# A change to a kernel

A Trainium2 kernel in Tile. Each change is traced through the code before it is run; then its result is given, and at the end why.

## The inputs

From the reference program:

~~~python
D_MODEL = 1024
BATCH = 1
SEQ = 2048
DEPTH = 1
D_MIX = D_MODEL
ATT_HEADS = 8
HEAD_DIM = 64
D_ATT = ATT_HEADS * HEAD_DIM
D_CONV = D_MIX - D_ATT
DILATED_PATTERNS = ((128, 1), (512, 4), (2048, 16))
ROPE_THETA = 500000.0
ROT_DIM = HEAD_DIM // 4
CONV_WIDTH = 31
N_MEM = 256
XATT_HEADS = 4
XATT_HEAD_DIM = D_MODEL // XATT_HEADS
D_FF = 4 * D_MODEL
D_IN = 3 * D_ATT + 2 * D_CONV
EPS = 1e-6
NEG_INF = -1e30
kernel_name = "hybrid_dilated_swa_conformer_encoder"
_drawn_inputs = setup_inputs
def setup_inputs(seed: int = 0) -> dict:
    key = jax.random.key(seed)
    ks = jax.random.split(key, 20)
    f32 = jnp.float32
    def w(k, shape, fan_in):
        return jax.random.normal(k, shape, f32) * (fan_in ** -0.5)
    def gain(k, shape):
        return 1.0 + 0.02 * jax.random.normal(k, shape, f32)
    return {
        "x": jax.random.normal(ks[0], (BATCH, SEQ, D_MODEL), f32),
        "mem": jax.random.normal(ks[1], (BATCH, N_MEM, D_MODEL), f32),
        "norm_mix_g": gain(ks[2], (DEPTH, D_MODEL)),
        "w_in": w(ks[3], (DEPTH, D_MODEL, D_IN), D_MODEL),
        "conv_w": w(ks[4], (DEPTH, CONV_WIDTH, D_CONV), CONV_WIDTH),
        "conv_b": 0.02 * jax.random.normal(ks[5], (DEPTH, D_CONV), f32),
        "conv_ln_g": gain(ks[6], (DEPTH, D_CONV)),
        "conv_ln_b": 0.02 * jax.random.normal(ks[7], (DEPTH, D_CONV), f32),
        "w_out": w(ks[8], (DEPTH, D_MIX, D_MODEL), D_MIX),
        "norm_x_g": gain(ks[9], (DEPTH, D_MODEL)),
        "norm_mem_g": gain(ks[10], (DEPTH, D_MODEL)),
        "w_xq": w(ks[11], (DEPTH, D_MODEL, D_MODEL), D_MODEL),
        "w_xk": w(ks[12], (DEPTH, D_MODEL, D_MODEL), D_MODEL),
        "w_xv": w(ks[13], (DEPTH, D_MODEL, D_MODEL), D_MODEL),
        "w_xo": w(ks[14], (DEPTH, D_MODEL, D_MODEL), D_MODEL),
        "norm_mlp_g": gain(ks[15], (DEPTH, D_MODEL)),
        "w_up": w(ks[16], (DEPTH, D_MODEL, D_FF), D_MODEL),
        "w_down": w(ks[17], (DEPTH, D_FF, D_MODEL), D_FF),
        "norm_final_g": gain(ks[18], (D_MODEL,)),
    }
def setup_inputs(seed=0):
    import zlib
    import numpy as np
    out = dict(_drawn_inputs(seed))
    spreads = {}
    factors = {'norm_mix_g': 5.658,
     'conv_b': 3.518,
     'conv_ln_g': 5.356,
     'conv_ln_b': 6.51,
     'norm_x_g': 8.0,
     'norm_mem_g': 8.0,
     'norm_mlp_g': 9.89,
     'norm_final_g': 8.463}
    for name, (base, spread) in spreads.items():
        noise = np.random.default_rng([zlib.crc32(name.encode()), seed]).standard_normal(out[name].shape)
        drawn = base * np.exp(spread * noise) if base else spread * noise
        out[name] = __import__('jax').numpy.asarray(drawn.astype(out[name].dtype))
    for name, factor in factors.items():
        out[name] = (out[name] * factor).astype(out[name].dtype)
    return out
~~~

## The kernel

This version passes the check below. Parts that the changes do not touch are left out, as marked.

~~~python
import math
from contextlib import ExitStack
from itertools import chain, islice
import numpy as np
import concourse.bass as bass
from concourse import mybir
from concourse.masks import make_identity
F32 = mybir.dt.float32
F32R = mybir.dt.float32r
F16 = mybir.dt.float16
BF16 = mybir.dt.bfloat16
I32 = mybir.dt.int32
# ... lines 13 to 18 left out
S = 2048
# ... lines 20 to 26 left out
XH = 4
# ... lines 28 to 31 left out
NG = S // 512
# ... lines 33 to 40 left out
def hybrid_layer(ctx, tc, A, out):
    nc = tc.nc
    ACT, DVE, POOL, PE = nc.scalar, nc.vector, nc.gpsimd, nc.tensor
# ... lines 44 to 52 left out
    psp = pool("psp", PSUM)
    banks = {"mm": (0, 1, 2), "a": (3, 4), "b": (5, 6), "c": (7,), "mem": "b"}
    turn = {}
    def ps(kind, name, shape=(P, 512), dtype=F32):
        if isinstance(banks[kind], str):
            kind = banks[kind]
        n = turn.get(kind, 0)
        turn[kind] = n + 1
        return psp.tile(list(shape), dtype, tag=f"bank{banks[kind][n % len(banks[kind])]}", name=name)
    last = {}
    def after(stack, *names):
        for nm in names:
            if nm in last:
                stack.enter_context(tc.issue_after(last[nm].ins))
    def pinned(gen, *names):
        while True:
            with ExitStack() as st:
                after(st, *names)
                if next(gen, st) is st:
                    return
            yield
    def weave(main, *sides):
        due = [0.0] * len(sides)
        for _ in main:
            for i, (side, rate) in enumerate(sides):
                due[i] += rate
                while due[i] >= 1:
                    due[i] -= 1
                    next(side, None)
    def drain(*gens):
        for g in gens:
            for _ in g:
                pass
    kscr = dr.tile([2, HD, H, 16, 160], F16, name="kscr")
    qscr = dr.tile([2, HD, H, S], F16, name="qscr")
    vtok = dr.tile([H // 2, 256 + S + 256, 2 * VW], F16, name="vtok")
    uscr = [dr.tile([P, 2080], F32, name=f"uscr{c}") for c in range(4)]
    xscr = [dr.tile([P, S], F32, name=f"xscr{k}") for k in range(KC)]
    cscr = [dr.tile([P, S], F32, name=f"cscr{c}") for c in range(4)]
    oscr = [dr.tile([S, 2 * ROW], F32, name=f"oscr{p}_1") for p in range(4)]
    ofar = [dr.tile([2, S, ROW], F32, name=f"oscr{p}_2") for p in range(4)]
    cath = [dr.tile([P, S], F16, name=f"cath{k}") for k in range(KC)]
    catl = [dr.tile([P, S], F16, name=f"catl{k}") for k in range(KC)]
# ... lines 96 to 99 left out
    ascr = dr.tile([XH // 2, P, KC, 2 * NMEM], F32, name="ascr")
# ... lines 101 to 155 left out
    def gmax2(dst, cols):
# ... lines 157 to 164 left out
        DVE.tensor_reduce(dst, pc[:, 0:n * P].rearrange("p (n m) -> p n m", n=n), axis=AX.X, op=ALU.max)
# ... lines 166 to 199 left out
    def loads_ahead(gens, n=1):
        for g in gens[:n]:
            next(g)
        for i, g in enumerate(gens):
            if i + n < len(gens):
                next(gens[i + n])
            yield
            next(g, None)
    def sums_of(dst, spans, op):
# ... lines 209 to 211 left out
        for i, (a, b) in enumerate(spans):
            DVE.tensor_reduce(dst[i], pc[:, a - lo:b - lo], axis=AX.X, op=op[i])
    def bounds():
        t = bd[:, 32:56]
        c = [t[:, i:i + 1] for i in range(24)]
        with ExitStack() as st:
            after(st, "pe", "dve")
            sums_of((c[0], c[2], c[3], c[4], c[5], c[20]), (UPS, OUTS, AS, BS, XS, DNS), (ALU.max,) + (ALU.add,) * 5)
# ... lines 220 to 222 left out
        with ExitStack() as st:
# ... lines 224 to 226 left out
            TT(c[11], c[9], c[10], op=ALU.add)
# ... lines 228 to 230 left out
            DVE.scalar_tensor_tensor(c[14], c[13], 512.0, c[12], op0=ALU.mult, op1=ALU.add)
            DVE.scalar_tensor_tensor(c[14], c[14], c[2], c[5], op0=ALU.mult, op1=ALU.add)
            DVE.scalar_tensor_tensor(c[14], c[4], 16.0, c[14], op0=ALU.mult, op1=ALU.add)
# ... lines 234 to 251 left out
            after(st, "dve")
            TS(v[:, 0:1], c[19], 1e-30, None, op0=ALU.max)
            POOL.tensor_tensor(v[:, 1:2], v[:, 0:1], mhalf, op=ALU.pow)
            TS(v[:, 2:3], v[:, 1:2], 3.75, None, op0=ALU.mult)
            TT(K_OUT, I_OUT, ITC, op=ALU.mult)
            TT(K_A, I_A, ITX, op=ALU.mult)
            TS(K_B, I_B, 1.0 / 256.0, None, op0=ALU.mult)
            DVE.scalar_tensor_tensor(K_UP, I_UP, v[:, 2:3], ITM, op0=ALU.mult, op1=ALU.mult)
            TT(v[:, 3:4], v[:, 2:3], v[:, 2:3], op=ALU.mult)
            DVE.reciprocal(K_DN, v[:, 3:4])
            TT(K_DN, K_DN, I_DN, op=ALU.mult)
            TS(vcat, vinv, TC, None, op0=ALU.mult)
            TS(gxm[:, 0:8], gv[:, 8:16], TX, None, op0=ALU.mult)
            TS(gxm[:, 8:16], gv[:, 16:24], TM, None, op0=ALU.mult)
            TS(gxm[:, 16:24], gxm[:, 8:16], -1.0, None, op0=ALU.mult)
        yield
    tiles_scaled = {}
    def wscale(raw, key):
        n = tiles_scaled[key] = 4 * len(tiles_scaled)
        q = lp.tile([P, 1024], BF16, tag="wjunk", name="wjunk")
        w = raw.rearrange("p a b -> p (a b)")
        DVE.tensor_tensor_reduce(q, w, w, 1.0, 0.0, ALU.mult, ALU.max, wsc[:, n + 3:n + 4])
        yield
        pow2(wsc[:, n:n + 1], wsc[:, n + 1:n + 2], wsc[:, n + 3:n + 4], 32768.0, "pe", "dve")
        t = wsc[:, n + 1:n + 2]
        DVE.tensor_tensor(t, t, sx[:, 1:2], op=ALU.mult)
        if key[0] == "a":
            c = cw[:, key[1]]
            DVE.tensor_scalar(c, c, t, None, op0=ALU.mult)
        else:
            DVE.tensor_scalar(wsc[:, n + 2:n + 3], t, 0.5 if key[0] == "g" else -0.125, None, op0=ALU.mult)
    def wcol(key, i):
        n = tiles_scaled[key] + i
        return wsc[:, n:n + 1]
    def gain(key, k):
        if key == "mem":
            return gm[:, k:k + 1]
        c = GV[key] + k
        return gv[:, c:c + 1]
    def rstd_col(dst, ss_ps, n, stat):
# ... lines 292 to 303 stand in the diff
    def wsplit2(wp, raw, name, scale, shape=(P, 8, P)):
        return split_to(wp.tile([P, 2, *shape[1:]], F16, tag="ws", name=f"ws_{name}", bufs=2), raw, scale)
    def split_to(t, raw, scale):
        ACT.activation(t[:, 0], raw, AF.Copy, scale=scale)
        last["split"] = DVE.scalar_tensor_tensor(t[:, 1], raw, scale, t[:, 0], op0=ALU.mult, op1=ALU.subtract)
        return t
    def two(t):
        return t[:, 0], t[:, 1]
    def wcols(w, c0, n=P, rows=None):
        v = w.rearrange("(k p) m -> p k m", p=P)
        return v[:, :, c0:c0 + n] if rows is None else v[:, rows[0]:rows[1], c0:c0 + n]
    def mm3(o, lh, ll, rh, rl, first, end, more=False):
        PE.matmul(o, lh, rh, start=first, stop=False, skip_group_check=more)
        PE.matmul(o, lh, rl, start=False, stop=False, skip_group_check=more)
        last["pe"] = PE.matmul(o, ll, rh, start=False, stop=end, skip_group_check=more)
    w_in, w_out = A["w_in"][0], A["w_out"][0]
    w_xq, w_xk, w_xv, w_xo = (A[n][0] for n in ("w_xq", "w_xk", "w_xv", "w_xo"))
    w_up, w_down = A["w_up"][0], A["w_down"][0]
    def conv_load(c, n, alloc):
        u = alloc("u", (P, 542), f"cu{c}_{n}")
        dma(u, uscr[c][:, 512 * n:512 * n + 542])
        return u
    def conv_unit(c, n, alloc, u, kept=None):
        acc = alloc("acc" if kept is None else f"cs{c}", (P, 512), f"cacc{c}_{n}")
        DVE.tensor_scalar(acc, u[:, 0:512], cw[:, c, 0:1], gain("conv_b", c), op0=ALU.mult, op1=ALU.add)
        for t in range(1, CW):
            DVE.scalar_tensor_tensor(acc, u[:, t:t + 512], cw[:, c, t:t + 1], acc, op0=ALU.mult, op1=ALU.add)
            if t % 4 == 0:
                yield
        if kept is None:
            dma(cscr[c][:, 512 * n:512 * (n + 1)], acc)
        else:
            kept.append(acc)
        yield
    def conv_ln(n, alloc, cs=None):
        sl = slice(512 * n, 512 * (n + 1))
        load = cs is None
        cs = cs or []
        for c in range(4 if load else 0):
            t = alloc(f"cs{c}", F32, f"lc{n}_{c}")
# ... lines 344 to 348 left out
        def colsum(key):
            pc = ps("c", f"lps{n}{key}")
            for j in range(4):
                last["pe"] = PE.matmul(pc[:, j:j + 1], sm[:, j * P:(j + 1) * P], ones[:, 0:1], start=True, stop=True)
            return pc[:, 0:4]
        DVE.tensor_tensor(sm, cs[0], cs[1], op=ALU.add)
        DVE.tensor_tensor(sm, sm, cs[2], op=ALU.add)
        DVE.tensor_tensor(sm, sm, cs[3], op=ALU.add)
# ... lines 357 to 362 left out
        for c in range(4):
            DVE.tensor_tensor(cs[c], cs[c], rb, op=ALU.add)
        ACT.activation(sm, cs[0], AF.Square)
        for c in range(1, 4):
            ACT.activation(q, cs[c], AF.Square)
            DVE.tensor_tensor(sm, sm, q, op=ALU.add)
# ... lines 369 to 371 left out
        DVE.tensor_scalar(col[1], colsum("v"), 1.0 / DCONV, EPS, op0=ALU.mult, op1=ALU.add)
        yield
        newton_rsqrt(col[0], col[1], col[2])
# ... lines 375 to 404 left out
    xna.update({n: pool(f"x{n}", stack=early, side="right") for n in (0, 1)})
# ... lines 406 to 411 left out
    def xtiles(n):
        m = 2 if n < 2 else 4
        for i in range(KC // m):
            for part, dst in (("h", XH_), ("l", XL_)):
                j = i if n < 2 else 2 * (n - 2) + i
                t = xpool(part, j, n if n < 2 else 3, f"x{part}{i}_{n}", (P, m, 512), F16)
                for e in range(m):
                    dst[m * i + e, n] = t[:, e]
# ... lines 420 to 426 left out
    def sumsq(sp, t, ss, j, n, dve):
        for e in range(2):
            q = sp.tile([P, 512], BF16, tag="junk", name="junk", bufs=1)
            o = ss[:, n * e + j:n * e + j + 1]
            if dve:
                DVE.tensor_tensor_reduce(q, t[e], t[e], 1.0, 0.0, ALU.mult, ALU.add, o)
            else:
                ACT.activation(q, t[e], AF.Square, accum_out=o)
    def rstd_nat(sp, nat, name):
# ... lines 436 to 440 left out
        DVE.tensor_tensor(ss[:, 0:n], ss[:, 0:n], ss[:, n:2 * n], op=ALU.add)
        if name[0] == "x":
            DVE.tensor_reduce(acc2[:, 72 + int(name[1]):73 + int(name[1])], ss[:, 0:n], axis=AX.X, op=ALU.add)
# ... lines 444 to 475 left out
    def memory(sp):
# ... lines 477 to 502 left out
            raw = (wp if i < 2 else mrw).tile(list(shape), F32, tag="raw", name=f"mraw_{name}", bufs=3 if i < 2 else 2)
# ... lines 504 to 510 left out
        def proj(w, name, th, tl):
            for j in range(KC):
                wh, wl = split(wcols(w, j * P), f"{name}{j}")
                pt = ps("mm", f"p{name}{j}")[:, 0:256]
# ... lines 515 to 535 left out
        th, tl = ttiles("k")
# ... lines 537 to 541 left out
        for h in range(XH):
            wt, wts = wts, []
            for k2 in range(4):
                pt = ps("mm", f"pa{h}{k2}")
                for q in range(2):
                    k = 2 * k2 + q
                    for e in range(2):
                        j = 2 * h + e
                        mm3(pt[:, q * 256:(q + 1) * 256], wt[e][0][:, k, :], wt[e][1][:, k, :],
                            th[j // 4][:, j % 4, :], tl[j // 4][:, j % 4, :], e == 0, e == 1)
                ev = t2(f"ea{h}{k2}")
                DVE.tensor_tensor(ev, pt, rbm.rearrange("p q m -> p (q m)"), op=ALU.mult)
                q_ = sp.tile([P, 512], BF16, tag="junk", name="junk", bufs=1)
                ACT.activation(q_, ev, AF.Square, accum_out=acc2[:, 36 + 4 * h + k2 + 4:37 + 4 * h + k2 + 4])
                dma(ascr[h // 2, :, 2 * k2:2 * k2 + 2, 256 * (h % 2):256 * (h % 2) + 256],
                    ev.rearrange("p (q m) -> p q m", q=2))
                if k2 % 2 == 0 and h < XH - 1:
                    wts.append(turned_w(2 * h + 2 + k2 // 2))
                    yield
            yield
        def rows_w(j):
            return split(w_xo[j * P:(j + 1) * P, :], f"xo{j}", (P, D))
        th, tl = ttiles("v")
        yield from proj(w_xv, "xv", th, tl)
        for j in range(2):
            wts.append(rows_w(j))
            yield
        for h in range(XH):
            wt, wts = wts, []
            for mc in range(2):
                for nh in range(2):
                    pt = ps("mm", f"pb{h}{mc}{nh}")
                    for e in range(2):
                        j = 2 * h + e
                        sl = slice(nh * 512, nh * 512 + 512)
                        ms = slice(mc * P, (mc + 1) * P)
                        mm3(pt, th[j // 4][:, j % 4, ms], tl[j // 4][:, j % 4, ms], wt[e][0][:, sl], wt[e][1][:, sl],
                            e == 0, e == 1)
                    ev = t2(f"eb{h}{mc}{nh}")
                    ACT.activation(ev, pt, AF.Copy, scale=rmem[:, mc:mc + 1])
                    q_ = sp.tile([P, 512], BF16, tag="junk", name="junk", bufs=1)
                    i_ = 56 + 4 * h + 2 * mc + nh
# ... lines 584 to 589 stand in the diff
            yield
    def linear(wh, wl, n):
        pt = ps("mm", "lin")
        drain(linear_steps(pt, wh, wl, n))
        return pt
    def linear_steps(pt, wh, wl, n):
        for k in range(KC):
            a, b = (wh[k], wl[k]) if isinstance(wh, list) else (wh[:, k, :], wl[:, k, :])
            mm3(pt, a, b, XH_[k, n], XL_[k, n], k == 0, k == KC - 1)
            if k < KC - 1:
                yield
    def pipeline(*units, done=0):
        def go(i, n=1):
            for _ in range(n if i < len(units) else 0):
                next(units[i])
        for i, n in enumerate((4, 3, 1)):
            go(i, n - done if i < 2 else n)
        for i, u in enumerate(units):
            go(i + 1)
            go(i + 3)
            for j, _ in enumerate(u):
                if j == 0:
                    go(i + 2)
                yield
            go(i + 2)
    def glu(c, ns, fine=False):
        sig = {}
        def unit(x, c0):
            again = (x, c) in tiles_scaled
            if not again:
                raw = wp.tile([P, 8, P], F32, tag="raw", name=f"raw_{x}{c}{ns[0]}", bufs=3)
                dma(raw, wcols(w_in, c0))
            yield
            if again:
                w = wp.tile([P, 2, 8, P], F16, tag="raw", name=f"wr_{x}{c}{ns[0]}", bufs=3)
                dma(w, gscr[2 * c + (x == "a")])
                yield
            else:
                yield from wscale(raw, (x, c))
            yield
            if not again:
                w = wsplit2(wp, raw, f"{x}{c}{ns[0]}", wcol((x, c), 0))
                dma(gscr[2 * c + (x == "a")], w)
            wh, wl = two(w)
            yield
            for n in ns:
                pt = ps("mm", "lin")
                for _ in linear_steps(pt, wh, wl, n):
                    if fine:
                        yield
                if x == "g":
                    sig[n] = t2(f"sig{c}_{n}")
                    last["act"] = ACT.activation(sig[n], pt, AF.Tanh, scale=wcol((x, c), 2))
                else:
                    u = t2(f"u{c}_{n}")
                    last["dve"] = DVE.scalar_tensor_tensor(u, sig[n], 1.0, pt, op0=ALU.add, op1=ALU.mult)
                    dma(uscr[c][:, 15 + 512 * n:15 + 512 * (n + 1)], u)
                yield
        return unit("g", 3 * DATT + DCONV + c * P), unit("a", 3 * DATT + c * P)
# ... lines 649 to 672 left out
    def lin_v(g, ns, again=False, fine=False):
        raws = []
        for e in range(0 if again else 2):
            raws.append(wp.tile([P, 8, P], F32, tag="raw", name=f"raw_v{g}{e}", bufs=3))
            dma(raws[e], wcols(w_in, 2 * DATT + 256 * g + P * e))
        yield
        if again:
            wv = lbv.tile([P, 2, 8, 256], F16, tag="wv", name=f"wvr{g}")
            dma(wv, vscr)
        yield
        yield
        if not again:
            wv = lbv.tile([P, 2, 8, 256], F16, tag="wv", name=f"wv{g}", bufs=2)
        wh, wl = two(wv)
        for e, raw in enumerate(raws):
            with ExitStack() as st:
                after(st, "pe")
                pc = ps("c", f"vbc{g}{e}")
                bcast_rows(pc, vmul[:, 2 * g + e:2 * g + e + 1], 1)
            DVE.tensor_tensor(raw, raw, pc[:, 0:P].unsqueeze(1).to_broadcast([P, KC, P]), op=ALU.mult)
            es = slice(e * P, (e + 1) * P)
            ACT.copy(wh[:, :, es], raw)
            POOL.tensor_tensor(wl[:, :, es], raw, wh[:, :, es], op=ALU.subtract)
        if not again and ns[-1] < NG - 1:
            dma(vscr, wv)
        yield
        for t in range(4 * ns[0], 4 * ns[-1] + 4):
            n, j = divmod(t, 4)
            pt = ps("mm", f"v{g}_{t}")[:, 0:256]
            for k in range(KC):
                sl = slice(j * P, (j + 1) * P)
                mm3(pt, XH_[k, n][:, sl], XL_[k, n][:, sl], wh[:, k, :], wl[:, k, :], k == 0, k == KC - 1)
                if fine and k % 2 and k < KC - 1:
                    yield
            st = lbv.tile([P, 4, VW], F16, tag="vst", name=f"vst{g}_{t}", bufs=6)
            POOL.memset(st[:, :, HD:HD + 2], 1.0)
            p3 = pt.rearrange("p (h d) -> p h d", d=HD)
            last["act"] = ACT.activation(st[:, :, 0:HD], p3, AF.Copy, scale=1.0 / VT)
            last["dve"] = DVE.scalar_tensor_tensor(st[:, :, HD + 2:VW], p3, 1.0 / VT, st[:, :, 0:HD], op0=ALU.mult,
                                                   op1=ALU.subtract)
            dma(vtok[2 * g:2 * g + 2, 256 + P * t:256 + P * (t + 1)].rearrange("r t e -> t r e"),
                st.rearrange("p (r h) e -> p r (h e)", r=2))
            if fine or t % 2:
                yield
    qkraw = {}
    def qk_load():
# ... lines 719 to 732 left out
        with ExitStack() as st:
# ... lines 734 to 736 left out
            DVE.tensor_reduce(v[:, 0:2], pc[:, 0:8].rearrange("p (a b) -> p a b", a=2), axis=AX.X, op=ALU.add)
# ... lines 738 to 752 left out
    def lin_qk(isq, c):
# ... lines 754 to 758 left out
        if c == 0:
# ... lines 760 to 765 left out
            for n in range(0 if isq else NG):
# ... lines 767 to 782 left out
        for n in range(NG):
            pt = linear(hi, lo, n)
            if c == 0:
# ... lines 786 to 788 left out
                last["dve"] = DVE.tensor_tensor(ct, pt, ropes[n, 0], op=ALU.mult)
                POOL.tensor_tensor(sw, sw, ropes[n, 1], op=ALU.mult)
                POOL.tensor_tensor(ct, ct, sw, op=ALU.add)
# ... lines 792 to 794 left out
            if isq:
                o = lbk.tile([P, 512], F16, tag="qh", name=f"qh_{nm}{n}", bufs=3)
                l = lbk.tile([P, 512], F16, tag="ql", name=f"ql_{nm}{n}", bufs=3)
                last["act"] = ACT.activation(o, src, AF.Copy, scale=ev)
                last["dve"] = DVE.scalar_tensor_tensor(l, src, ev, o, op0=ALU.mult, op1=ALU.subtract)
# ... lines 800 to 802 left out
            else:
                s3 = src.rearrange("p (i r) -> p r i", r=16)
                fh, fl = (t[:, :, PADI + 32 * n:PADI + 32 * n + 32] for t in far)
                last["act"] = ACT.activation(fh, s3, AF.Copy, scale=ev)
                last["dve"] = DVE.scalar_tensor_tensor(fl, s3, ev, fh, op0=ALU.mult, op1=ALU.subtract)
            if n == NG - 1:
                for y, t in enumerate(far):
                    store(kscr[y], t, (slice(0, 16), slice(0, 160)), None if y else nc.scalar)
            yield
    def ln_tiles(pl):
        def alloc(role, dtype, name, shape=(P, 512)):
            if role[:3] == "col":
                return pl.tile(list(shape), F32, tag="cl_" + role, name=name)
            return pl.tile(list(shape), dtype, tag="u", name=name, bufs=2)
        return alloc
    def conv_units(pl, n, cs=(0, 1, 2, 3), ahead=True, kept=None):
        def alloc(role, shape, name):
            return pl.tile(list(shape), F32, tag=role, name=name, bufs=1 if role[:2] == "cs" else 2)
        u = conv_load(cs[0], n, alloc)
        yield
        yield
        for i, c in enumerate(cs):
            nxt = conv_load(cs[i + 1], n, alloc) if ahead and i + 1 < len(cs) else None
            yield from conv_unit(c, n, alloc, u, kept)
            u = nxt or (conv_load(cs[i + 1], n, alloc) if i + 1 < len(cs) else None)
    def conv(pl, n):
        cs = []
        yield from pinned(conv_units(pl, n, kept=cs), "dve")
        yield from pinned(conv_ln(n, ln_tiles(pl), cs), "pe", "act", "dve")
    def both(*gens):
        for _ in zip(*gens):
            yield
        drain(*gens)
    def edges():
        zrow = wp.tile([64, 1, VR], F16, tag="raw", name="zrow", bufs=3)
        DVE.memset(zrow, 0.0)
        zb = zrow.to_broadcast([64, 4, VR])
        for t0 in (0, 256 + S):
            dma(vtok[:, t0:t0 + 256].rearrange("r (q x) e -> q r (x e)", q=64), zb)
        for c in range(4):
            dma(uscr[c][:, 0:15], zero[:, 0:15])
            dma(uscr[c][:, 15 + S:2080], zero[:, 0:17])
    with ExitStack() as st:
        sp = pool("stage", stack=st)
        setup0()
        mg = memory(sp)
        next(mg)
# ... lines 850 to 864 stand in the diff
        weave(islice(steps, 9), (later, 2.2), (qkl, 1.2))
        drain(later, qkl)
    mems.close()
    mems.close()
    edges()
    vsc = vscale()
    scn = pinned(chain(scan(), bounds()), "pe", "act")
    with ExitStack() as st:
        cu = pool("conv0", stack=st)
        conv0 = pinned(conv_units(cu, 0, ahead=False), "dve")
        with ExitStack() as st2:
            lbk = pool("lin_k", stack=st2)
            weave(islice(steps, 2), (vsc, 0.4))
            weave(islice(steps, 32), (vsc, 0.4), (conv0, 0.78), (scn, 1.6))
            drain(vsc)
            next(steps)
        lbv = pool("lin_v", stack=st)
        weave(islice(steps, 3), (scn, 2))
        weave(islice(steps, 5), (conv0, 1.05), (scn, 2))
        frest = [u for c in range(4) for u in glu(c, (2, 3), True)]
        for u in frest[:2] * 2:
            next(u)
        weave(steps, (conv0, 1.05), (scn, 2))
        drain(conv0, scn)
    early.close()
    kq = pool("att_keys", side="right")
    aq = pool("att_q", side="right")
    mask = pool("mask", side="right").tile([P, 6 * 256 + P], F32, name="mask")
    dma(mask, A["masks"])
    wk = pool("att_work", side="right")
    wk.tile([P, 144], F32, name="wpad")
    def att_probs(pat, m, so, dst, mn):
        nk = dst.shape[1]
        last["dve"] = DVE.tensor_tensor_reduce(dst, so, mask[:, 256 * m:256 * m + nk], SCORE, 3e38, ALU.add, ALU.min, mn)
        last["act"] = ACT.activation(dst, dst, AF.Exp, bias=mn, scale=-1.0)
    def att_turn(sm):
        pt = ps("T", "pt", (P, 4, P))
        for j in range(4):
            last["pe"] = PE.transpose(pt[:, j, :], sm[:, j, :], ident)
# ... lines 904 to 906 left out
        DVE.tensor_tensor(pl, pt, ph, op=ALU.subtract)
        return ph, pl
    def att_pv(o, th_, tl_, vv, first, end):
        PE.matmul(o, th_, vv[:, 0:HD + 1], start=first, stop=False)
        PE.matmul(o[:, 0:HD], th_, vv[:, HD + 2:VW], start=False, stop=False)
        last["pe"] = PE.matmul(o, tl_, vv[:, 0:HD + 1], start=False, stop=end)
# ... lines 913 to 918 left out
    def score_room():
        if len(banks["S"]) < 2:
            sring.clear()
            t = ps("S", "s")
            return [t[:, 0:256], t[:, 256:512]]
        if not sring:
            sring.update(n=0, t=[ps("S", "s") for _ in range(2)])
        sring["n"] += 1
        return [t[:, 256 * (sring["n"] % 2):][:, 0:256] for t in sring["t"]]
    def score(o, q_, qs, kv):
        for x in range(2):
            last["pe"] = PE.matmul(o, q_[x][:, qs], kv, start=x == 0, stop=x == 1)
# ... lines 931 to 938 left out
        qh = kq.tile([P, 512], F16, tag="qh", name=f"qh{p}{h}", bufs=2)
# ... lines 940 to 949 left out
    def far_q(h):
        t = kq.tile([P, S], F16, tag="k", name=f"qh3_{h}", bufs=2)
# ... lines 952 to 955 left out
    def att_far(p2_, h, k, vt, q, done):
        pr, hh = divmod(h, 2)
        o8 = {}
        def unit(rq):
# ... lines 960 to 966 left out
            for z in range(4):
                score(so[z], q, slice(4 * rq + z, S, 16), k[:, 4 * rq + z, PADI:PADI + P])
# ... lines 969 to 973 left out
            opt = ps("O", "opt3", (P, 4, HD + 1))
# ... lines 975 to 982 left out
            if rq == 3:
                done()
# ... lines 985 to 995 left out
    def combine(p, pr, o0):
# ... lines 997 to 1026 left out
        W.tensor_tensor(dn, sm_[:, 1], sm_[:, 2], op=ALU.add)
        W.tensor_tensor(dn, dn, sm_[:, 3], op=ALU.add)
# ... lines 1029 to 1034 left out
        at = aq.tile([P, 4, 2, HD], F32, tag="cat", name=f"cat{p}{pr}")
# ... lines 1036 to 1039 left out
        for x in parts:
            W.tensor_tensor(at, at, x, op=ALU.add)
# ... lines 1042 to 1044 left out
        with ExitStack() as st:
            after(st, "pe", "act", "dve")
            pt = ps("T", f"catT{p}{pr}")
# ... lines 1048 to 1055 left out
    def att_units(p, far, then):
# ... lines 1057 to 1062 left out
        def load_v(pr, pats):
            q = POOL if p == 1 and pr == 0 else None
            if 2 in pats and far:
                vt[2] = far.tile([P, 16, 2 * VW], F16, tag="v3", name=f"v3_{pr}")
                dma(vt[2].rearrange("i r e -> i (r e)"), vtok[pr][256:256 + S].rearrange("(i r) e -> i (r e)", r=16))
            if 0 in pats:
                vt[0] = aq.tile([P, 5, 2 * VW], F16, tag="v1", name=f"v1_{p}{pr}")
# ... lines 1070 to 1073 left out
                vt[1] = aq.tile([P, 2, 4, 2 * VW], F16, tag="v2", name=f"v2_{p}{pr}")
# ... lines 1075 to 1077 left out
        def unit(pr, hh, pat, g, k, q_, opt, o0):
# ... lines 1079 to 1087 left out
            for z in range(2):
# ... lines 1089 to 1093 left out
                else:
                    qs = slice(blk, 512, 4)
                    kv = k[:, blk:16:4, 0:64].rearrange("p r (c i) -> p c r i", c=2)
                    m = 3 if p == 0 else (5 if p == NG - 1 else 4)
# ... lines 1098 to 1105 left out
            if g == 0:
                opt.append(ps("O", "opt", (P, 4, HD + 1)))
# ... lines 1108 to 1156 left out
    def att(p, far=None):
        comb = iter(())
        def then(pr, o0):
            nonlocal comb
            drain(comb)
            comb = combine(p, pr, o0)
            next(comb)
        a = None
        b = [None] * (2 if far else 1)
        for i, u in enumerate(chain(att_units(p, far, then), (None,) * 2)):
            if u:
                next(u)
            yield
            if a:
                next(a)
            with ExitStack() as st:
                if far and a:
                    after(st, "pe")
                for g in b if far and i == 50 else b[:1]:
                    if g:
                        next(g, None)
            next(comb, None)
            yield
            a, b = u, (b[1:] if i < 50 else []) + [a]
        for _ in comb:
            yield
    turn_w = [0]
    def wtile(name, n, shape):
        i = turn_w[0] % n
        turn_w[0] += 1
        pl, tag, bufs = (wp, "ws", 2) if i < 2 else (wq, "ws", 2) if i < 4 else (wp, "raw", 3)
        return pl.tile([P, 2, *shape[1:]], F16, tag=tag, name=f"ws_{name}", bufs=bufs)
    def flat(t):
        return t.rearrange("p h a b -> p (h a b)")
    unsaved = []
    def save(n):
        while len(unsaved) > n:
            key, t = unsaved.pop(0)
            with ExitStack() as st:
                after(st, "load")
                dma(wst[key], flat(t))
    def wpost(src, name, scale, shape=(P, 8, P), key=None, p=0):
        if p and key is not None:
            save(0)
            t = wtile(name, 7, shape)
            dma(flat(t), wst[key])
            return two(t)
        raw = wp.tile(list(shape), F32, tag="raw", name=f"raw_{name}", bufs=3)
        last["load"] = dma(raw, src)
        save(1)
        t = split_to(wtile(name, 4, shape), raw, scale)
        if key is not None:
            unsaved.append((key, t))
        return two(t)
    wout = {}
    def ahead(m):
        yield
        raw = wp.tile([P, 8, P], F32, tag="raw", name=f"raw_o0{m}", bufs=3)
        dma(raw, wcols(w_out, m * P))
        yield
        yield
# ... lines 1218 to 1224 stand in the diff
    for q in "hl":
        for half in range(2):
            t = ct0.tile([P, 4, 512], F16, tag=f"c{q}{half}", name=f"cat{q}0{half}")
            for e in range(4):
                cats[0][q, 4 * (1 - half) + e] = t[:, e]
    with ExitStack() as st:
        p2_ = pool("att_far", stack=st, side="right")
        p2_.tile([P, 16, 160], F16, tag="k3", name="k3", bufs=2)
        qlow3 = low_parts(p2_, S, 2, "ql3")
        p2_.tile([P, 176], F32, name="farpad")
        lbv = pool("far_v", stack=st)
        rest = pinned(pipeline(*frest[:2], lin_v(1, (2, 3), True, True), *frest[2:], ahead(0), ahead(1), done=2), "pe")
        for _ in range(38):
            next(rest)
        c01 = []
        def ln_alloc(role, dtype, name, shape=(P, 512)):
            if role[:3] == "col":
                return top.tile(list(shape), F32, tag="cl_" + role, name=name)
            if role in ("cs0", "cs1"):
                if not c01:
                    c01.append(aq.tile([P, 2, 512], F32, tag="ld", name="lc01"))
                return c01[0][:, int(role[2])]
            if role in ("cs2", "cs3", "sum"):
                return aq.tile(list(shape), F32, tag={"cs2": "cth", "cs3": "ctl", "sum": "cat"}[role], name=name)
            return t2(name, dtype)
        ln0 = pinned(conv_ln(0, ln_alloc), "pe", "dve")
        first = pinned(att(0, p2_), "pe")
        weave(islice(first, 50), (ln0, 0.33), (rest, 1.0))
        drain(ln0)
        weave(islice(first, 74), (rest, 1.0))
        drain(rest)
    lin.close()
    banks.update(mm=(0, 1, 2), ux=(0,), uy=(1,), uz=(2,), O=(7,))
    wq = pool("w_post", side="right")
    xp_ = pool("post_x")
    zp = pool("post_z")
    yp = pool("post_y")
    pp = pool("post")
    cv = pool("conv")
    sw = pool("sums")
    def tmp(name, bufs=5, dtype=F32, shape=(P, 512)):
        return pp.tile(list(shape), dtype, tag="tmp", name=name, bufs=bufs)
    def xquad(q, j, name):
        return xp_.tile([P, 4, 512], F16, tag=f"x{q}{j}", name=name)
    def ytile(q, k, name, dtype=F16):
        return yp.tile([P, 512], dtype, tag=f"y{q}{k}", name=name)
    def add_sq(hsl, ssum, first):
        if first:
            ACT.activation(ssum, hsl, AF.Square)
        else:
            q = tmp("sq")[:, 0:hsl.shape[1]]
            ACT.activation(q, hsl, AF.Square)
            DVE.tensor_tensor(ssum, ssum, q, op=ALU.add)
    def ssum_tile(name):
        return pp.tile([P, 512], F32, tag="ssum", name=f"ssum{name}", bufs=2)
    def rstd_from(ssum):
        pc = ps("c", "nps")
        n = ssum.shape[1] // P
        for j in range(n):
            PE.matmul(pc[:, j:j + 1], ssum[:, j * P:(j + 1) * P], ones[:, 0:1], start=True, stop=True)
        r = top.tile([P, 8], F32, tag="nr", name="nr", bufs=2)
        rstd_col(r[:, 0:n], pc[:, 0:n], n, top)
        return r
    def load_cat(p, half):
        d = cats.setdefault(p, {})
        for q in "hl":
            t = ct0.tile([P, 4, 512], F16, tag=f"c{q}{half}", name=f"cat{q}{p}{half}")
            for e in range(4):
                d[q, 4 * (1 - half) + e] = t[:, e]
        for j in range(2):
            load_pair(p, half, j)
    def load_pair(p, half, j):
        for q, src in (("h", cath), ("l", catl)):
            for e in range(2):
                k = 4 * (1 - half) + 2 * j + e
                dma(cats[p][q, k], src[k][:, 512 * p:512 * (p + 1)])
    def resid_linear(load, rhs, korder, resid, hs, ssum, scale, gains, y, name, steps=False, wide=False, put=None):
        for ms in ((0, 1, 2, 3) if wide else (0, 1, 2), () if wide else (3,), (4,), (5,), (6,), (7,)):
# ... lines 1303 to 1305 left out
            for ks in [korder[a:b] for a, b in zip(cuts, cuts[1:])] if len(ms) > 1 else (korder,):
                for m, (wh, wl) in zip(ms, wt):
                    if m not in pts:
                        pts[m] = ps("m3" if wide and m == 3 else "mm", f"{name}{m}")
                    for k in ks:
                        mm3(pts[m], wh[:, k, :], wl[:, k, :], rhs["h", k], rhs["l", k], k == korder[0], k == korder[-1])
                    if steps and ks[-1] != korder[-1]:
                        yield
                    if ks[-1] == korder[-1]:
                        h = hs[m]
                        g = gains[:, m:m + 1]
                        last["dve"] = DVE.scalar_tensor_tensor(h, pts[m], scale, resid(m), op0=ALU.mult, op1=ALU.add)
# ... lines 1318 to 1324 left out
    def prep(fgs):
# ... lines 1326 to 1336 left out
        for fg in fgs:
            for j in range(2):
# ... lines 1339 to 1349 left out
                DVE.tensor_tensor(s1, a21, a22, op=ALU.add)
# ... lines 1351 to 1379 left out
            ready.add(fg)
# ... lines 1381 to 1397 left out
    def put_columns(one, two_, hs):
        def put(m, h, g):
# ... lines 1400 to 1411 left out
            DVE.scalar_tensor_tensor(t[:, 0:256], hs[k][:, 256:512], gxm[:, 16 + k:17 + k], v[:, 256:512], op0=ALU.mult, op1=ALU.add)
            DVE.scalar_tensor_tensor(t[:, 256:512], hs[k][:, 0:256], gxm[:, 8 + k:9 + k], t[:, 0:256], op0=ALU.mult, op1=ALU.add)
# ... lines 1414 to 1428 left out
    def quad(p, fg, src, sink, rsb):
# ... lines 1430 to 1441 left out
        def kept(pt, n):
            e = tmp(f"{n}{p}{fg}")
            last["act"] = ACT.copy(e, pt)
            return e
        def done(e, pt, i, z):
            DVE.tensor_tensor(e, e, pt, op=ALU.add)
            e3 = halved(e)
            last["dve"] = DVE.scalar_tensor_tensor(e3, e3, 0.0, rsb[:, 256 * z:256 * z + 256].unsqueeze(1).to_broadcast([P, 2, 256]),
# ... lines 1450 to 1452 left out
        X, Y, Z = (ps(f"{'q' if p == NG - 1 else 'u'}{x}", "up") for x in "xyz")
# ... lines 1454 to 1459 left out
        done(e1, Y, 0, 0)
# ... lines 1461 to 1468 left out
        done(e4, X, 1, 1)
        Y = ps("qy" if p == NG - 1 else "uy", "up")
# ... lines 1471 to 1473 left out
        done(e3, Y, 1, 0)
        prod(Z, [[t[:, e, 4 * j:4 * j + 4] for e in range(2)] for j in range(2)], "B22", True)
        done(e2, Z, 0, 1)
        yield
    def post(p):
# ... lines 1479 to 1487 left out
        mlp = last_mlp(hs, env) if p == NG - 1 else None
        if mlp:
            next(mlp)
# ... lines 1491 to 1499 left out
        def soft(sp_, t):
            mx = top.tile([P, 2], F32, tag="xmx", name="xmx", bufs=3)
            dn = top.tile([P, 2], F32, tag="xdn", name="xdn", bufs=3)
            pe = tmp("xp")
# ... lines 1504 to 1513 left out
        def turn_probs(pth, ptl, t, pe):
            pb = ps("T", "ptx", (P, 4, P))
# ... lines 1516 to 1520 left out
        banks.update(xs=(0, 1, 2, 3), S=(4,))
        for hp in range(XH // 2):
# ... lines 1523 to 1526 left out
            for kk in range(4):
# ... lines 1528 to 1533 left out
                        k = 2 * kk + k2
                        mm3(sps[t], y["h", k][:, js], y["l", k][:, js], ah[:, k2, :], al[:, k2, :], k == 0, k == KC - 1)
                    if len(late) > 2 or (late and kk == 0):
                        turn_probs(*late.pop(0))
                    if kk == 3:
                        late.append((pth, ptl, t, soft(sps[t], t)))
                if mlp and hp:
                    next(mlp)
                yield
        banks["S"] = (3, 4)
        src = put = None
        if p:
            one, two_, src = columns(p)
            put = put_columns(one, two_, hs)
            y = None
        else:
            y = ytiles("m")
        ssum = ssum_tile(f"x{p}")
        xl = resid_linear(lambda m: wpost(bscr[m], f"b{p}{m}", S_B), pr_, list(range(KC)), lambda m: hs[m], hs, ssum, K_B,
                          gxm[:, 8:16], y, f"x{p}_", True, put=put)
        for _ in range(3):
            next(xl)
            if late:
                turn_probs(*late.pop(0))
        yield from xl
        order = (5, 6, 7, 3, 4, 0, 1, 2) if p == 2 else range(8)
        rsb = ssum
        def hidden_tiles(i, fg):
            return [xquad(q, i, f"hh{q}{p}_{fg}") for q in "hl"]
        opened = None
        if p == 2:
            opened = hidden_tiles(0, order[0])
            opened = (opened, quad(p, order[0], src, into(opened), rsb))
            next(opened[1])
        elif mlp:
            env.update(src=src, rsb=rsb)
            next(mlp)
        def norm(step, st={}):
            with ExitStack() as es:
# ... lines 1573 to 1578 stand in the diff
                    ACT.activation(rsb, rb, AF.Copy, scale=K_UP)
        held = None if p > 1 else []
        if held is None:
            norm(0)
            norm(1)
        FG = 8
        if p == NG - 1:
            yield from mlp
            return
        for g in range(FG // 2):
            end = g == FG // 2 - 1
            hh = {}
            fgs = order[2 * g:2 * g + 2]
            for i, fg in enumerate(fgs):
                ht, main_quad = opened if opened else (hidden_tiles(i, fg), None)
                opened = None
                for q, t in zip("hl", ht):
                    for j in range(4):
                        hh[q, 4 * i + j] = t[:, j]
                ks = (0, 1, 2, 3, 4, 5, 6, 7)
                if src and (p == 2 or fg > 4):
                    while fg not in ready:
                        next(prepping[p])
                    yield from main_quad or quad(p, fg, src, into(ht), rsb)
                    ks = (0, 1, 2, 3, 6, 7, 4, 5)
                    continue
                for c in range(4):
                    wh, wl = wpost(wcols(w_up, fg * 512 + c * P), f"u{p}{fg}_{c}", S_UP, (P, 8, P), 4 * fg + c, p)
                    pt = ps("mm", "up")
                    for z in range(2 if src else 0):
                        for k in range(KC):
                            n = f"B{1 + k // 4}{1 + z}"
                            mm3(halved(pt)[:, z], wh[:, k, :], wl[:, k, :], src[n]("h", k % 4), src[n]("l", k % 4),
                                k == 0, k == KC - 1)
                    for k in range(0 if src else KC):
                        mm3(pt, wh[:, k, :], wl[:, k, :], y["h", k], y["l", k], k == 0, k == KC - 1)
                    def finish(pt, j):
                        r = tmp("rl")
                        last["dve"] = DVE.scalar_tensor_tensor(r, pt, 0.0, rsb, op0=ALU.max, op1=ALU.mult)
                        ACT.activation(r, r, AF.Square)
                        last["act"] = ACT.copy(hh["h", j], r)
# ... lines 1620 to 1630 left out
            if end:
                drain(prepping.get(p, ()))
                fsum = ssum_tile(f"f{p}")
                load_cat(p + 1, 0)
            for mp2 in range(4):
                ws = [wpost(wcols(w_down, mp2 * 256, 256, (4 * fg, 4 * fg + 4)), f"d{p}{fg}_{mp2}", S_DN, (P, 4, 256),
                            32 + 4 * fg + mp2, p) for fg in fgs]
                for e in range(2):
                    m = 2 * mp2 + e
                    es = slice(P * e, P * e + P)
                    pt = ps("mm", "dn")
# ... lines 1642 to 1644 left out
                    last["dve"] = DVE.scalar_tensor_tensor(hs[m], pt, K_DN, hs[m], op0=ALU.mult, op1=ALU.add)
# ... lines 1646 to 1654 left out
        for j in range(4):
            c0 = P * j
            for g in range(2):
                ot = ytile("l", 2 * j + g, f"ot{p}{c0}{g}", F32)
                pt = ps("T", "ot")
# ... lines 1660 to 1667 left out
    def last_mlp(hs, env):
        FG, p = 8, NG - 1
# ... lines 1670 to 1680 left out
        def blocks(fg):
            q = {}
            def sink(e, i, z):
# ... lines 1684 to 1688 left out
                DVE.tensor_tensor(e, e, q[1, 1], op=ALU.add)
# ... lines 1690 to 1702 left out
                t = aq.tile([P, 1024], F32R, tag="v2", name=name)
# ... lines 1704 to 1723 left out
        def seven(fg, ws, more_):
            half = {"A11": A1, "S3": S3, "S4": S4, "A12": A12, "A22": A22, "S2": S2, "S1": S1}
            at = {k: (lambda x, j, t, k=k: half[k][x][:, j, P * t:P * t + P]) for k in half}
            X, Y, Z = ([ps(kind, "dn") for _ in range(2)] for kind in ("ux", "uy", "uy"))
            for n, (key, pts, more, t0, c0) in enumerate((
# ... lines 1729 to 1731 left out
                for t in range(2):
# ... lines 1733 to 1736 left out
                    last["dve"] = DVE.scalar_tensor_tensor(a, pts[t], K_DN, a, op0=ALU.mult, op1=ALU.add)
                if n < 3:
                    more_[n]()
        def plain(fg, todo):
            ws = [wpost(wcols(w_down, m * 256, 256, (4 * fg, 4 * fg + 4)), f"d{p}{fg}_{m}", S_DN, (P, 4, 256),
                        32 + 4 * fg + m, p) for m in range(4)]
            for t in range(4):
                for c in range(2):
# ... lines 1745 to 1751 left out
                    last["dve"] = DVE.scalar_tensor_tensor(a, pt, K_DN, a, op0=ALU.mult, op1=ALU.add)
# ... lines 1753 to 1755 left out
        ws = {}
# ... lines 1757 to 1763 left out
        banks.update(qx=(4,), qy=(7, 5), qz=(6,), ux=(0, 1), uy=(2, 3), tr=(0, 1, 2, 3))
# ... lines 1765 to 1776 left out
        next(gen)
        yield
        for n in range(8):
            to_rows(n)
            if n % 2 and n < 7:
                next(gen)
        for fg in range(FG - 1):
# ... lines 1784 to 1790 left out
            next(gen)
            if fg % 2:
                drain(plain(fg, todo))
# ... lines 1794 to 1797 left out
            for _ in range(3):
                next(gen)
        ss = top.tile([P, 8], F32, tag="fin", name="fin")
        for t, c, a in plain(FG - 1, []):
# ... lines 1802 to 1805 left out
            DVE.tensor_tensor(sq, ss[:, 2 * t:2 * t + 1], ss[:, 2 * t + 1:2 * t + 2], op=ALU.add)
# ... lines 1807 to 1812 left out
    for p in range(NG):
        main = post(p)
        if p == 0:
            banks.update(S=(3,), m3=(4,))
            main_ = pinned(main, "pe")
            weave(islice(main_, 4), (first, 2))
            weave(islice(main_, 8), (first, 0.5))
            drain(first)
        sides = []
        if p + 1 < NG:
# ... lines 1823 to 1825 left out
            weave(islice(main, 23 if p else 14), *sides)
            sides.append((cg, 0.85))
            if p:
                weave(islice(main, 4), *sides)
                sides.append((prepping[p], 1.0))
        weave(main, *sides)
        drain(*(g for g, _ in sides))
def _constants():
# ... lines 1834 to 1848 left out
    ang = np.arange(S, dtype=np.float32)[:, None] * freqs.astype(np.float32)[None, :]
    cos, sin = np.cos(ang).T, np.sin(ang).T
# ... lines 1851 to 1857 left out
def kernel(**inputs):
# ... lines 1859 to 1866 left out
    src.update(_constants())
# ... lines 1868 to 1878 left out
    got = tuple(r.results[0][f"out_{i}_dram"] for i in range(len(_OUTS)))
    return got[0]
~~~

## The check

Each version is built for the chip and then run in the instruction-level simulator with its race detector on. The run must end, and the outputs must be finite and agree with the reference within bounds. A version can fail by a data race, a semaphore race, a deadlock, NaN or inf, wrong values, a read of memory that it has not written, or a refusal by the build. The simulator fills memory that was never written with NaN and refuses most reads of bytes that still belong to an earlier tile. Tile gives a tile its slot at its first write; tiles of one tag take their slots in the order in which the code first writes them, while other ready work may be reordered; a deadlock over slots is found when the kernel is built.

## Change 1, to the kernel above

~~~diff
--- before.py
+++ after.py
@@ -292,12 +292,12 @@
         v = stat.tile([P, 8], F32, tag="st_v", name="st_v", bufs=2)
         t = stat.tile([P, 8], F32, tag="st_t", name="st_t", bufs=2)
         DVE.tensor_scalar(v[:, :n], ss_ps, 1.0 / D, EPS, op0=ALU.mult, op1=ALU.add)
-        newton_rsqrt(dst, v[:, :n], t[:, :n])
+        last["root"] = newton_rsqrt(dst, v[:, :n], t[:, :n])
     def newton_rsqrt(dst, v, t):
         POOL.tensor_tensor(dst, v, mhalf.to_broadcast([P, v.shape[1]]), op=ALU.pow)
         DVE.tensor_tensor(t, dst, dst, op=ALU.mult)
         DVE.scalar_tensor_tensor(t, t, -0.5, v, op0=ALU.mult, op1=ALU.mult)
-        DVE.scalar_tensor_tensor(dst, t, 1.5, dst, op0=ALU.add, op1=ALU.mult)
+        return DVE.scalar_tensor_tensor(dst, t, 1.5, dst, op0=ALU.add, op1=ALU.mult)
     def bcast_rows(dst_ps, col, n):
         for j in range(n):
             PE.transpose(dst_ps[:, j * P:(j + 1) * P], col[:, j:j + 1].to_broadcast([P, P]), ident)
@@ -584,6 +584,8 @@
                     DVE.tensor_tensor_reduce(q_, ev, ev, 1.0, 0.0, ALU.mult, ALU.max, acc2[:, i_:i_ + 1])
                     dma(bscr[4 * nh:4 * nh + 4, :, 2 * h + mc, :].rearrange("m p c -> p m c"),
                         ev.rearrange("p (m c) -> p m c", c=P))
+                    if h == XH - 1:
+                        yield
                 if h < XH - 1:
                     wts.append(rows_w(2 * h + 2 + mc))
                     yield
@@ -850,15 +852,23 @@
         next(mg)
         setup()
         xp = xprep(sp, (0, 1))
+        alln = tuple(range(NG))
+        early01 = (0, 1)
         weave(islice(mg, 12), (xp, 0.34))
-        weave(mg, (xp, 0.65))
-        drain(xp)
-        alln = tuple(range(NG))
-        banks["mm"] = (0, 1, 2, 5, 6)
-        early01 = (0, 1)
+        weave(islice(mg, 26), (xp, 0.65))
         units = [u for c in range(3) for u in glu(c, early01)]
         units += [lin_qk(isq, c) for c in range(4) for isq in (False, True)]
-        steps = pipeline(*units, *glu(3, early01), lin_v(0, alln), lin_v(1, early01))
+        def lead():
+            next(units[0])
+            next(units[1])
+            for u in units[:2]:
+                next(u)
+                next(u)
+                yield
+        weave(mg, (xp, 0.65), (lead(), 1))
+        drain(xp)
+        banks["mm"] = (0, 1, 2, 5, 6)
+        steps = pipeline(*units, *glu(3, early01), lin_v(0, alln), lin_v(1, early01), done=3)
         qkl = qk_load()
         next(steps)
         later = xprep(sp, (2, 3))
@@ -1218,7 +1228,7 @@
         t = split_to(wtile(f"o0{m}", 4, (P, 8, P)), raw, S_OUT)
         wout[m] = two(t)
         yield
-    banks.update(mm=(0, 1), S=(3, 4), T=(5, 6), O=(7, 2), c="T")
+    banks.update(mm=(0, 1), S=(3, 4), T=(5, 6, 2), O=(7,), c="T")
     qlow = low_parts(kq, 512, 2, "ql")
     ct0 = pool("cat0", side="right")
     cats[0] = {}
@@ -1573,6 +1583,7 @@
                 after(es, *(("pe",) if p < 2 else ()))
                 if step == 0:
                     st[0] = rstd_from(ssum)
+                    last["dve"] = last["root"]
                 elif step == 1:
                     rb = ps("c", "nrb")
                     bcast_rows(rb, st[0], 4)
~~~

### Trace

1. Hunks in diff order.
   - (a) `rstd_col` stores the return of `newton_rsqrt` in `last["root"]`.
   - (b) `newton_rsqrt` returns its last DVE instruction.
   - (c) `memory`, head 3 of the value loop: four added yields, one per (mc, nh).
   - (d) Stage block: `mg` is woven for 26 steps, then with `lead()`. `lead()` advances `units[0]` and `units[1]`, touching wp tag "raw", lp "wjunk", `wsc` and bank 7. `pipeline(..., done=3)` follows.
   - (e) `banks.update(mm=(0, 1), S=(3, 4), T=(5, 6, 2), O=(7,), c="T")`: bank 2 moves from O to T.
   - (f) `norm(0)` sets `last["dve"] = last["root"]`.

2. Hunks a, b and f. Is `last["root"]` set before it is read? `st[0] = rstd_from(ssum)` calls `rstd_col`, which assigns it on the line before the read. The object is a DVE instruction like the other values of `last["dve"]`, so `.ins` exists. Later edges point backwards to an instruction already traced. The arithmetic is unchanged, and this closes.

3. Hunk c. At h=3, mc=0, nh=0, `pt` has been evacuated into `ev`, the junk tile is written, and the DMA to `bscr` is traced before the yield. No PSUM accumulation is open there. `xprep` may take the "junk" slot in between, since the reduce that wrote `q_` is already traced. It closes.

4. Hunk d, step counts. `lead` trip 1: unit 0 one next (raw loaded), unit 1 one next (raw loaded), unit 0 two nexts (the reduce, then `pow2` and the scale), yield. Trip 2: unit 1 two nexts, yield. Each stands at 3. `done=3` then gives `go(0, 1)`, `go(1, 0)` and `go(2, 1)`, so the counts are 4, 3, 1. The former `done=0` also gave 4, 3, 1. This agrees provided `lead` gets two nexts.

5. Does it get them? The visible yields after `ttiles("k")` are 3+3+3+1=10 for the key heads. Then come those of `proj` (left out), 2 for `rows_w`, 3×3=9 for value heads 0 to 2, and 4+1=5 for head 3. The steps consumed first are 1+12+26=39. With eight yields for each of two `proj` calls and two for the first turned weights, the total is 44, which leaves five, all in head 3. The exact count rests on lines left out. On that count `lead` has its two nexts.

6. Slots of "raw" in wp (3). The last `rows_w` is `rows_w(2 * h + 2 + mc)` at h=2, mc=1, index 7. Under the count of step 5, `lead` begins after it, so no memory load queues behind the unit tiles. `lp`, `wp` and `wsc` exist, since no pool is opened between the old and the new place of the call. `sx[:, 1:2]` is read before `drain(xp)`; its writer is left out. `pow2` takes bank "c" (7), with edges only to earlier instructions.

7. Hunk e, at the place itself. mm 0,1; S 3,4; T 5,6,2; O 7; all disjoint, eight banks, "c" aliasing T. With one O bank, an `opt` opened at g==0 stays open until its pair's last group. Whether a far unit's `opt3` falls between near g=0 and g=1 depends on lines 1108 to 1156, left out. It stays open as a possible cycle.

8. How long does the T list live? After `lin.close()` the line reads `banks.update(mm=(0, 1, 2), ux=(0,), uy=(1,), uz=(2,), O=(7,))`. It takes bank 2 back for mm and resets O, but T is not named. Later updates (`S=(3,), m3=(4,)`, then `xs=(0, 1, 2, 3), S=(4,)`, then `qx...tr`) do not name T either. From there tag "bank2" serves both mm and T. Before the change O was the borrower, and this line returned the bank.

9. Sharing a tag is not a race by itself, because Tile makes the second tile wait for the first one's release. The question is whether a T tile can be asked for while an mm tile of bank 2 is held open by work traced later.

10. Post(0), first trips. `main_ = pinned(main, "pe")`; `weave(islice(main_, 4), (first, 2))`, then 8 steps at 0.5. `first` is itself `pinned(att(0, p2_), "pe")`, and 50+74=124 of its steps are spent. `resid_linear` takes `ms` of three or four outputs: `pts[m] = ps(... "mm", ...)` for m=0,1,2 uses banks 0,1,2 in some rotation, so exactly one of them is bank 2. It works through `korder` in chunks with `if steps and ks[-1] != korder[-1]: yield`. The group is closed only by `k == korder[-1]`. The call for the out projection is left out, but the chunks, `wide` and `m3=(4,)` set up just before this weave fit it.

11. Between those yields `first` runs two steps per main step. It does `att_turn`: `pt = ps("T", "pt", (P, 4, P))`, and `combine`: `pt = ps("T", f"catT{p}{pr}")`. T rotates 5, 6, 2, so three consecutive requests always include bank 2. About four units remain in the pipeline, plus the last combine, which is at least three T requests over the woven steps.

12. Follow the request that lands on bank 2. Its first `PE.transpose` needs the release of `pts[m]`. That release needs the last `mm3` of `pts[m]` and the DVE evacuation, both traced later. That `mm3` follows those of the middle chunks, which run under `main_`, pinned to `last["pe"]`. `att_turn` has set `last["pe"]` to the waiting transpose. So the transpose waits for the matmul and the matmul may not issue before the transpose: a cycle. Reordering of ready work cannot break it, since the edge is explicit.

13. Is there an escape without pins? If the bank-2 request is `catT` of the last pair, its output goes to the tiles of `cats[0]`. These are `rhs["h", k]` and `rhs["l", k]` for the late k of the same open `pts`. The matmul then needs that data as well, and the cycle holds by data alone.

14. Later places. In `post(p)` the `xs=(0, 1, 2, 3)` score tiles are held over the four kk trips with yields. `turn_probs` asks `ps("T", "ptx", ...)` inside them, and the attention of p+1 runs beside them. These are more openings of the same kind, met after the first.

15. Weighing. Hunks a, b, c and f close. Hunk d closes on the visible counts, with `sx` unseen. Hunk e leaves bank 2 in T while mm holds it open across yields under PE pins. What can spare it is only a rotation or chunk order in unseen lines that never puts bank 2 inside an open group, which is unlikely with three T requests in a row. The forecast is a slot deadlock found while the kernel is built.

Verdict before the run: it deadlocks (chance of passing: 17 in 100).

### Result

The version deadlocked.

~~~text
DeadlockException: Deadlock detected!
Tile v2_11_9844 (needed by I-9845, InstDMACopy from kernel.py::48) is waiting for a slot of tag 'v2' of pool 'att_q' (bufs=1); all of that tag's slots are held by v2_10_8817.
Tile ws_o04_8871 (needed by I-8872, InstActivation from kernel.py::307) is waiting for a slot of tag 'ws' of pool 'weights' (bufs=2); all of that tag's slots are held by ws_o00_8111, ws_o01_8488.
Tile cu2_1_10134 (needed by I-10135, InstDMACopy from kernel.py::48) is waiting for a slot of tag 'u' of pool 'conv' (bufs=2); all of that tag's slots are held by cu0_1_9578, cu1_1_9723.
Tile raw_o07_9032 (needed by I-9033, InstDMACopy from kernel.py::48) is waiting for a slot of tag 'raw' of pool 'weights' (bufs=3); all of that tag's slots are held by raw_o04_8869, raw_o05_8916, raw_o06_8972.
Tile v1_11_9717 (needed by I-9718, InstDMACopy from kernel.py::48) is waiting for a slot of tag 'v1' of pool 'att_q' (bufs=1); all of that tag's slots are held by v1_10_8811.
Tile ws_o06_8974 (needed by I-8975, InstActivation from kernel.py::307) is waiting for a slot of tag 'ws' of pool 'w_post' (bufs=2); all of that tag's slots are held by ws_o02_8570, ws_o03_8575.
Tile catT03_8784 (needed by I-8785, InstMatmult from kernel.py::1059) is waiting for a slot of tag 'bank2' of pool 'psp' (bufs=1); all of that tag's slots are held by o0_2_8668.
Tile s_9181 (needed by I-9183, InstMatmult from kernel.py::940) is waiting for a slot of tag 'bank4' of pool 'psp' (bufs=1); all of that tag's slots are held by o0_3_8703.
Tile k13_9891 (needed by I-9892, InstDMACopy from kernel.py::48) is waiting for a slot of tag 'k' of pool 'att_keys' (bufs=2); all of that tag's slots are held by k11_8954, k12_9435.
Tile qh13_9893 (needed by I-9894, InstDMACopy from kernel.py::48) is waiting for a slot of tag 'qh' of pool 'att_keys' (bufs=2); all of that tag's slots are held by qh11_8956, qh12_9437.
[cut]
~~~

## Trying a fix

Steps 8 to 13 found this. `catT03`, a T tile from `combine`, waits for `bank2`, held by `o0_2`, an open mm tile. The message is cut. After `lin.close()`, T must give back bank 2 in the `banks.update` where mm takes it; the earlier loan stays.

~~~diff
--- before.py
+++ after.py
@@ -1265,5 +1265,5 @@
         drain(rest)
     lin.close()
-    banks.update(mm=(0, 1, 2), ux=(0,), uy=(1,), uz=(2,), O=(7,))
+    banks.update(mm=(0, 1, 2), ux=(0,), uy=(1,), uz=(2,), O=(7,), T=(5, 6))
     wq = pool("w_post", side="right")
     xp_ = pool("post_x")
~~~

From `lin.close()` on, T and its alias "c" rotate over banks 5 and 6 as they did before the change, so `catT03` no longer asks for `bank2` while `o0_2` is open. The three T banks stay for the first attention steps, where mm has only 0 and 1. No space is added. What remains is a fault hidden so far: the early read of `sx`, the trip count of `lead`, or the single O bank, none of them named in the printed part. Chance of passing: 86 in 100.

The patched version passed the check.

The pass confirms that returning bank 2 where `mm` takes it removes the deadlock; the patched version was not run on a chip. The patch cures the fault, and the order it puts between T tiles after `lin.close()` is the one that two banks gave before the change. It gives up the third T bank after `lin.close()` and keeps it for the attention steps before. The printed code shows no second place to mend. Hunks a to d and f ran only together, so none is proven alone.

## Why change 1 failed

A bank tag has one slot, so a tile waits until the holder is released; when that release needs work ordered after the waiting tile, neither can go. The message names `catT03` as the waiting tile and `o0_2` as the holder. It does not say which link makes the end of `o0_2` need `catT03`: the data link of step 13 would do, and the lines that would settle it are partly left out. Before the change T stayed on 5 and 6, and the borrower of bank 2 was O, which the line after `lin.close()` reset to `O=(7,)`.

On a chip. The build stops while the instructions are being ordered, so no program exists and nothing reaches a chip.

The trace in hindsight. The forecast was right. Step 8 decided it, and step 13 picked the right request. Step 12 puts the wait elsewhere: "`att_turn` has set `last["pe"]` to the waiting transpose"; the tile that waits on bank 2 comes from `combine`, not from `att_turn`. Step 11 ("About four units remain", "at least three T requests") and the `proj` count in step 5 rest on left-out lines. The patched version keeps `O=(7,)` in attention and the `lead()` change, so the doubts of steps 5, 6 and 7 did no harm in that run. Step 14's openings need bank 2 in T, so the patched version lacks them.

To carry over. When a change lends a PSUM bank to another kind in a `banks` table, follow every later `banks.update` and check that the borrower is reset by the one which takes the bank back, or before it. If it is not, look for a tile held on that bank, by an open accumulation or by a read still to come, whose release needs, or is ordered after, a tile that waits for the bank; without such a link, sharing the bank only makes one tile wait.
